# A change to a kernel

A Trainium2 kernel in Tile. Each change is traced through the code before it is run; then its result is given, and at the end why.

## The inputs

From the reference program:

~~~python
D_MODEL = 1024
BATCH = 1
SEQ = 512
DEPTH = 1
CHUNK = 64
Q_BLOCK = 128
N_MEM = 256
HEAD_DIM = 64
A_HEADS = 4
A_QK_DIM = HEAD_DIM
A_V_DIM = 2 * HEAD_DIM
B_HEADS = 8
B_DIM = HEAD_DIM
B_LEFT_CHUNKS = 8
B_BAND = B_LEFT_CHUNKS + 1
REL_CLIP = 128
C_HEADS = 4
C_DIM = 128
D_FF = 2816
ROPE_THETA = 10000.0
EPS = 1e-6
NEG = -1e30
N_BRANCH = 3
A_Q = A_HEADS * 2 * A_QK_DIM
A_V = A_HEADS * A_V_DIM
B_W = B_HEADS * B_DIM
C_W = C_HEADS * C_DIM
BRANCH_W = 512
IN_COLS = 2 * A_Q + A_V + 3 * B_W + C_W
kernel_name = "hybrid_streaming_diff_chunk_mem_layer"
_first_inputs = setup_inputs
_narrow_inputs = setup_inputs
~~~

The reference program's inputs, by name, type and shape:

~~~text
x: float32 [1, 512, 1024]
mem: float32 [1, 256, 1024]
ffn1_norm: float32 [1, 1024]
ffn1_wg: float32 [1, 1024, 2816]
ffn1_wu: float32 [1, 1024, 2816]
ffn1_wd: float32 [1, 2816, 1024]
mix_norm: float32 [1, 1024]
w_in: float32 [1, 1024, 3584]
a_q_norm: float32 [1, 64]
a_k_norm: float32 [1, 64]
a_lambda: float32 [1, 4, 64]
a_sub_norm: float32 [1, 128]
b_q_norm: float32 [1, 64]
b_k_norm: float32 [1, 64]
b_rel_bias: float32 [1, 8, 257]
mem_norm: float32 [1, 1024]
w_mem_kv: float32 [1, 1024, 1024]
c_q_norm: float32 [1, 128]
c_k_norm: float32 [1, 128]
w_gate: float32 [1, 1024, 3072]
b_gate: float32 [1, 3072]
w_branch: float32 [1, 3, 512, 1024]
w_out: float32 [1, 1024, 1024]
ffn2_norm: float32 [1, 1024]
ffn2_wg: float32 [1, 1024, 2816]
ffn2_wu: float32 [1, 1024, 2816]
ffn2_wd: float32 [1, 2816, 1024]
final_norm: float32 [1, 1024]
~~~

## The kernel

This version passes the check below.

~~~python
import math
from contextlib import ExitStack
import numpy as np
import concourse.bass as bass
import concourse.tile as tile
from concourse import mybir
from concourse.masks import make_identity
from concourse._compat import with_exitstack
F32 = mybir.dt.float32
F32R = mybir.dt.float32r
AF = mybir.ActivationFunctionType
ALU = mybir.AluOpType
AX = mybir.AxisListType
PSUM = bass.MemoryType.PSUM
P = 128
D = 1024
S = 512
NT = S // P
ND = D // P
DFF = 2816
NF = DFF // P
NM = 256
NMT = NM // P
EPS = 1e-6
NEG = -1e30
LAMBDA_INIT = 0.8 - 0.6 * math.exp(-0.3 * 0)
C_SCALE = 128 ** -0.5
@with_exitstack
def layer_kernel(ctx: ExitStack, tc: tile.TileContext, a: dict, out: bass.AP):
    nc = tc.nc
    base = ctx.enter_context(tc.tile_pool(name="base", bufs=1))
    pp = ctx.enter_context(tc.tile_pool(name="pp", bufs=1, space=PSUM, reuse_waits="tile"))
    BANKS = {"s": 2, "g": 2, "p": 1, "o": 1, "t": 2}
    def f32(ap):
        return ap.bitcast(F32)
    def bank(tag):
        return pp.tile([P, 512], F32, tag=tag, name="ps_" + tag, bufs=BANKS[tag])
    turn = [0]
    def pair():
        tags = (("s", "s"), ("g", "g"), ("p", "o"))[turn[0] % 3]
        turn[0] += 1
        return [bank(t) for t in tags]
    def buf4k(name):
        return base.tile([P, 1024], F32, tag="raw", name=name, bufs=5)
    def split(raw, hi, lo):
        nc.scalar.copy(out=hi, in_=raw)
        nc.vector.tensor_tensor(out=lo, in0=raw, in1=f32(hi), op=ALU.subtract)
    def load(src, n):
        raw = buf4k("wraw")[:, :n]
        dst = raw
        if len(src.shape) == 3:
            dst = raw.rearrange("p (a b) -> p a b", a=src.shape[1])
        nc.sync.dma_start(out=dst, in_=src)
        return raw
    def weight(src, n):
        raw = load(src, n)
        hi = base.tile([P, 1024], F32R, tag="whi", name="whi", bufs=4)[:, :n]
        lo = base.tile([P, 1024], F32R, tag="wlo", name="wlo", bufs=4)[:, :n]
        split(raw, hi, lo)
        return hi, lo
    def mm3(ps, st, mv, first, last):
        nc.tensor.matmul(ps, lhsT=st[0], rhs=mv[0], start=first, stop=False)
        nc.tensor.matmul(ps, lhsT=st[0], rhs=mv[1], start=False, stop=False)
        return nc.tensor.matmul(ps, lhsT=st[1], rhs=mv[0], start=False, stop=last)
    def tiny(name, n=8, bufs=4):
        return base.tile([P, 8], F32, tag="y_" + name, name=name, bufs=bufs)[:, :n]
    def rsqrt(ms, who=""):
        n = ms.shape[-1]
        rs = tiny("rs" + who, n)
        nc.gpsimd.tensor_tensor(out=rs, in0=ms, in1=mhalf[:, :n], op=ALU.pow)
        return rs
    def rsqrt_mean(ss, n, inv, who):
        ms = tiny("ms" + who, n)
        nc.vector.tensor_scalar(out=ms, in0=ss, scalar1=inv, scalar2=EPS, op0=ALU.mult, op1=ALU.add)
        return rsqrt(ms, who)
    def load_gain(name):
        g = buf4k("gain")
        nc.sync.dma_start(out=g, in_=a[name].partition_broadcast(P))
        return g
    def square_half(src, dump, ss):
        nc.scalar.activation(out=dump, in_=src, func=AF.Square, scale=1.0 / 32.0, accum_out=ss)
    def norm_half(xn, src, rs, gain, dh):
        d = slice(dh * 512, dh * 512 + 512)
        nc.vector.scalar_tensor_tensor(out=xn[:, d], in0=src[:, d], scalar=rs, in1=gain[:, d],
                                       op0=ALU.mult, op1=ALU.mult)
    def transpose_half(xn, hh, hl, t, dh):
        ps = bank("t")
        for k in range(4):
            c = (dh * 4 + k) * P
            nc.tensor.transpose(ps[:, k * P:(k + 1) * P], xn[:, c:c + P], ident)
        cols = slice(t * P, (t + 1) * P)
        split(ps.rearrange("p (k t) -> p k t", k=4), hh[:, dh * 4:dh * 4 + 4, cols], hl[:, dh * 4:dh * 4 + 4, cols])
    def norm_T(src, ss, gain, h, t):
        ms = tiny("ms", 1)
        nc.vector.tensor_scalar(out=ms, in0=ss[:, 0:1], scalar1=EPS, scalar2=ss[:, 1:2], op0=ALU.add, op1=ALU.add)
        rs = rsqrt(ms)
        xn = buf4k("xn")
        for dh in range(2):
            norm_half(xn, src, rs, gain, dh)
            transpose_half(xn, h[0], h[1], t, dh)
    def rows_T(src, gain, h, t):
        ss = tiny("ss", 2)
        dump = buf4k("sq")
        for dh in range(2):
            d = slice(dh * 512, dh * 512 + 512)
            square_half(src[:, d], dump[:, d], ss[:, dh:dh + 1])
        norm_T(src, ss, gain, h, t)
    def new_hT():
        hh = base.tile([P, ND, S], F32R, tag="hh", name="hh")
        hl = base.tile([P, ND, S], F32R, tag="hl", name="hl")
        return hh, hl
    x_dram = nc.dram_tensor("x_mid", (S, D), F32, kind="Internal").ap()
    x_sb = base.tile([P, NT, D], F32, tag="xy", name="x_sb")
    x_v = a["x"].rearrange("(t p) d -> p t d", p=P)
    for t in range(NT):
        nc.sync.dma_start(out=x_sb[:, t, :], in_=x_v[:, t, :])
        if t == 0:
            gain1 = load_gain("ffn1_norm")
    ident = base.tile([P, P], F32, name="ident")
    make_identity(nc, ident)
    identr = base.tile([P, P], F32R, name="identr")
    nc.vector.tensor_copy(out=identr, in_=ident)
    mhalf = base.tile([P, 8], F32, name="mhalf")
    nc.vector.memset(mhalf, -0.5)
    def add_product(x_sb, stat, nk, w, scale, after=None):
        chunks = [(k, min(2, nk - k)) for k in range(0, nk, 2)]
        ntail = 3
        sss = {}
        for dh in range(2):
            d = slice(dh * 512, dh * 512 + 512)
            acc = pair() + pair()
            def chunk(c):
                k0, n = c
                src = w[k0 * P:(k0 + n) * P, d].rearrange("(k p) d -> p k d", p=P)
                return weight(src, n * 512)
            def mms(t, c, wc):
                k0, n = c
                for k in range(n):
                    mm3(acc[t], stat(k0 + k, t), (wc[0][:, k * 512:k * 512 + 512], wc[1][:, k * 512:k * 512 + 512]),
                        k0 + k == 0, k0 + k == nk - 1)
            for c in chunks[:-ntail]:
                wc = chunk(c)
                for t in range(NT):
                    mms(t, c, wc)
            rest = [(c, chunk(c)) for c in chunks[-ntail:]]
            for t in range(NT):
                for c, wc in rest:
                    mms(t, c, wc)
                nc.vector.scalar_tensor_tensor(out=x_sb[:, t, d], in0=acc[t], scalar=scale, in1=x_sb[:, t, d],
                                               op0=ALU.mult, op1=ALU.add)
                if after:
                    if dh == 0:
                        sss[t] = tiny("sst", 2)
                    square_half(x_sb[:, t, d], acc[t], sss[t][:, dh:dh + 1])
                    if dh == 1:
                        after(t, sss[t])
    def ffn(pre, x_sb, h, after, between=None):
        w1 = a[pre + "_w1"]
        wd = a[pre + "_wd"]
        hh, hl = h
        nf = NF // 2
        with tc.tile_pool(name=pre, bufs=1, reuse_waits="tile") as fp:
            for half in range(2):
                f0 = half * nf
                gt = []
                def up_mm(ps, w, c0, c1):
                    for k in range(ND):
                        o = slice(k * P, (k + 1) * P)
                        mm3(ps[:, c0:c1], (w[0][:, o], w[1][:, o]), (hh[:, k, c0:c1], hl[:, k, c0:c1]),
                            k == 0, k == ND - 1)
                def finish(ps_g, ps_u):
                    sg = fp.tile([P, S], F32, tag="sg", name="sg", bufs=2)
                    nc.scalar.activation(out=sg, in_=ps_g, func=AF.Silu)
                    pr = fp.tile([P, S], F32, tag="pr", name="pr", bufs=2)
                    nc.vector.tensor_tensor(out=pr, in0=sg, in1=ps_u, op=ALU.mult)
                    gh = fp.tile([P, S], F32R, tag="gh", name="gh", bufs=nf)
                    gl = fp.tile([P, S], F32R, tag="gl", name="gl", bufs=nf)
                    split(pr, gh, gl)
                    gt.append((gh, gl))
                ft = 0
                while ft < nf:
                    group = 2 if half == 0 and ft == 0 else 1
                    ws, pss = [], []
                    for i in range(group):
                        ws.append([weight(w1[f0 + ft + i, j], 1024) for j in range(2)])
                        pss.append(pair())
                    for c0, c1 in [(0, 256), (256, 512)] if group == 2 else [(0, 512)]:
                        for i in range(group):
                            for j in range(2):
                                up_mm(pss[i][j], ws[i][j], c0, c1)
                    for i in range(group):
                        finish(*pss[i])
                    ft += group
                def stat(k, t):
                    return tuple(g[:, t * P:(t + 1) * P] for g in gt[k])
                add_product(x_sb, stat, nf, wd[f0 * P:(f0 + nf) * P, :], 0.5, after if half else None)
                if half == 0 and between:
                    between()
    memp = tc.tile_pool(name="memp", bufs=1, reuse_waits="tile")
    mem_pool = memp.__enter__()
    mT = [mem_pool.tile([P, ND, NM], F32R, name=n) for n in ("mh", "ml")]
    def mem_rows():
        gain = load_gain("mem_norm")
        for t in range(NMT):
            mt = buf4k("mt")
            nc.sync.dma_start(out=mt, in_=a["mem"][t * P:(t + 1) * P, :])
            rows_T(mt, gain, mT, t)
    h1 = new_hT()
    for t in range(NT):
        rows_T(x_sb[:, t, :], gain1, h1, t)
    mix_in = {}
    def row_mix(t, ss):
        if t == 0:
            mix_in["g"] = load_gain("mix_norm")
            mix_in["h"] = new_hT()
        norm_T(x_sb[:, t, :], ss, mix_in["g"], mix_in["h"], t)
        nc.sync.dma_start(out=x_dram[t * P:(t + 1) * P, :], in_=x_sb[:, t, :])
    ffn("ffn1", x_sb, h1, row_mix, between=mem_rows)
    h2 = mix_in["h"]
    def heads(ap, n):
        return ap.rearrange("p (h d) -> p h d", h=n)
    def mem_product(c0):
        acc = [bank("s") for _ in range(NMT)]
        for c in range(4):
            w = weight(a["w_mem_kv"][c * 256:(c + 1) * 256, c0:c0 + 512].rearrange("(k p) n -> p k n", p=P), 1024)
            for t in range(NMT):
                for j in range(2):
                    k, o = 2 * c + j, slice(j * 512, j * 512 + 512)
                    mm3(acc[t], tuple(m[:, k, t * P:(t + 1) * P] for m in mT), (w[0][:, o], w[1][:, o]),
                        k == 0, k == ND - 1)
        return acc
    mk_ps = mem_product(0)
    mk_raw = []
    for t in range(NMT):
        mk = buf4k("mk")
        nc.scalar.copy(out=mk[:, 0:512], in_=mk_ps[t])
        mk_raw.append(mk)
    mv_ps = mem_product(512)
    mv = base.tile([P, NMT, 512], F32, tag="kx", name="mv", bufs=2)
    for t in range(NMT):
        nc.scalar.copy(out=mv[:, t, :], in_=mv_ps[t])
    memp.__exit__(None, None, None)
    y_sb = base.tile([P, ND, S], F32, tag="xy", name="y_sb")
    mix = tc.tile_pool(name="mix", bufs=1, reuse_waits="tile")
    mp = mix.__enter__()
    def bcast(name, src, n):
        g = mp.tile([P, n], F32, name=name)
        nc.sync.dma_start(out=g, in_=src.partition_broadcast(P))
        return g
    gcq = bcast("gcq", a["c_q_norm"], 128)
    gck = bcast("gck", a["c_k_norm"], 128)
    gsub = bcast("gsub", a["a_sub_norm"], 128)
    nc.vector.tensor_scalar(out=gsub, in0=gsub, scalar1=1.0 - LAMBDA_INIT, scalar2=None, op0=ALU.mult)
    gb = mp.tile([P, 2, 64], F32, name="gb")
    ga = mp.tile([P, 2, 64], F32, name="ga")
    for g, pre in ((ga, "a"), (gb, "b")):
        nc.sync.dma_start(out=g[:, 0, :], in_=a[pre + "_q_norm"].partition_broadcast(P))
        nc.sync.dma_start(out=g[:, 1, :], in_=a[pre + "_k_norm"].partition_broadcast(P))
        nc.vector.tensor_scalar(out=g[:, 0, :], in0=g[:, 0, :], scalar1=0.125, scalar2=None, op0=ALU.mult)
    cg = mp.tile([P, NT, 2, 64], F32, name="cg")
    sg = mp.tile([P, NT, 2, 64], F32, name="sg")
    rope = a["rope"].rearrange("(t p) c j -> p t c j", p=P)
    for c in range(2):
        nc.sync.dma_start(out=cg[:, :, c, :], in_=rope[:, :, 0, :])
        nc.sync.dma_start(out=sg[:, :, c, :], in_=rope[:, :, 1, :])
        nc.gpsimd.tensor_tensor(out=cg[:, :, c, :], in0=cg[:, :, c, :],
                                in1=ga[:, c, :].unsqueeze(1).broadcast_to([P, NT, 64]), op=ALU.mult)
        for hf in range(2):
            o, i = slice(hf * 32, hf * 32 + 32), slice(32 - hf * 32, 64 - hf * 32)
            nc.gpsimd.tensor_tensor(out=sg[:, :, c, o], in0=sg[:, :, c, o],
                                    in1=ga[:, c, i].unsqueeze(1).broadcast_to([P, NT, 32]), op=ALU.mult)
    la = mp.tile([P, 2, 2, 64], F32, tag="y2", name="la", bufs=2)
    nc.sync.dma_start(out=la, in_=a["a_lambda"].rearrange("(u v) d -> u v d", u=2).partition_broadcast(P))
    lp = mp.tile([P, 2, 64], F32, tag="yb", name="lp", bufs=2)
    nc.vector.tensor_tensor(out=lp, in0=la[:, :, 0, :], in1=la[:, :, 1, :], op=ALU.mult)
    le = mp.tile([P, 4], F32, name="le")
    nc.vector.tensor_reduce(out=le[:, 0:2], in_=lp, axis=AX.X, op=ALU.add)
    nc.scalar.activation(out=le[:, 0:2], in_=le[:, 0:2], func=AF.Exp)
    nlam = le[:, 2:3]
    nc.vector.tensor_scalar(out=nlam, in0=le[:, 1:2], scalar1=-LAMBDA_INIT, scalar2=le[:, 0:1],
                            op0=ALU.add, op1=ALU.subtract)
    hb = mp.tile([P, 24], F32, name="hb")
    with nc.allow_non_contiguous_dma(reason="3072 words, once"):
        nc.sync.dma_start(out=hb, in_=a["b_gate"].rearrange("(n p) -> p n", p=P))
    nc.vector.tensor_scalar(out=hb, in0=hb, scalar1=0.5, scalar2=None, op0=ALU.mult)
    def head_norm(src, dst, sq):
        nh, hd = src.shape[1], src.shape[2]
        nc.scalar.activation(out=sq, in_=src, func=AF.Square)
        ss = tiny("hss", nh)
        nc.vector.tensor_reduce(out=ss, in_=sq, axis=AX.X, op=ALU.add)
        rs = rsqrt_mean(ss, nh, 1.0 / hd, "h")
        nc.vector.tensor_tensor(out=dst, in0=src, in1=rs.unsqueeze(2).broadcast_to([P, nh, hd]), op=ALU.mult)
    def p_tile(name):
        return mp.tile([P, 512], F32, tag="p", name=name, bufs=4)
    def pT_tile(name):
        return mp.tile([P, 512], F32, tag="pT", name=name, bufs=2)
    def norm4(src):
        yn, sq = p_tile("yn"), pT_tile("sq")
        head_norm(heads(src, 4), heads(yn, 4), heads(sq, 4))
        return yn
    def heads_T(yn, gain, hi, lo, t):
        v = heads(yn, 4)
        nc.vector.tensor_tensor(out=v, in0=v, in1=gain.unsqueeze(1).broadcast_to([P, 4, 128]), op=ALU.mult)
        ps = bank("t")
        for h in range(4):
            nc.tensor.transpose(ps[:, h * P:(h + 1) * P], v[:, h, :], ident)
        cols = slice(t * P, (t + 1) * P)
        split(heads(ps, 4), hi[:, :, cols], lo[:, :, cols])
    def proj_rows(ps, chunks, t, n):
        cols = slice(t * P, (t + 1) * P)
        for k in range(ND):
            w = chunks[k // 2]
            o = slice((k % 2) * n, (k % 2) * n + n)
            mm3(ps[:, :n], (h2[0][:, k, cols], h2[1][:, k, cols]), (w[0][:, o], w[1][:, o]), k == 0, k == ND - 1)
            yield
    def new_oT(name):
        return (mp.tile([P, 4, S], F32R, tag="oh", name=name + "h", bufs=2),
                mp.tile([P, 4, S], F32R, tag="ol", name=name + "l", bufs=2))
    mkT = [base.tile([P, 4, NM], F32R, tag="w4", name=n, bufs=2) for n in ("mkh", "mkl")]
    for t in range(NMT):
        heads_T(norm4(mk_raw[t][:, 0:512]), gck, *mkT, t)
    def p_transposed(pt, n):
        ps = bank("t")
        for j in range(n):
            nc.tensor.transpose(ps[:, j * P:(j + 1) * P], pt[:, j * P:(j + 1) * P], ident)
        pT = pT_tile("pT")
        nc.scalar.copy(out=pT[:, :n * P], in_=ps[:, :n * P])
        return pT
    class MemStep:
        cq = new_oT("cq")
        ws = [weight(a["w_in"][c * 256:(c + 1) * 256, 3072:3584].rearrange("(k p) n -> p k n", p=P), 1024)
              for c in range(4)]
        def __init__(self, i):
            self.i = i
            self.qs = slice(i * P, (i + 1) * P)
        def proj(self):
            ps = bank("p")
            yield from proj_rows(ps, self.ws, self.i, 512)
            self.yn = norm4(ps)
        def qt(self):
            heads_T(self.yn, gcq, *self.cq, self.i)
        def sc(self):
            ch, cl = self.cq
            qs = self.qs
            self.sum = tiny("sum", 4)
            self.pts = []
            for hp in range(2):
                s_ps = bank("s")
                sv = heads(s_ps, 2)
                for j in range(2):
                    h = 2 * hp + j
                    mm3(sv[:, j, :], (ch[:, h, qs], cl[:, h, qs]), (mkT[0][:, h, :], mkT[1][:, h, :]), True, True)
                nm = tiny("nm", 2)
                nc.vector.tensor_reduce(out=nm, in_=sv, axis=AX.X, op=ALU.max, negate=True)
                nc.vector.tensor_scalar(out=nm, in0=nm, scalar1=C_SCALE, scalar2=None, op0=ALU.mult)
                pt = p_tile("p")
                for j in range(2):
                    h = 2 * hp + j
                    nc.scalar.activation(out=heads(pt, 2)[:, j, :], in_=sv[:, j, :], func=AF.Exp, scale=C_SCALE,
                                         bias=nm[:, j:j + 1], accum_out=self.sum[:, h:h + 1])
                self.pts.append(pt)
        def pt(self):
            self.pT = [p_transposed(pt, 4) for pt in self.pts]
        def pv(self):
            self.o = bank("o")
            for hp, pT in enumerate(self.pT):
                for j in range(4):
                    h, m = 2 * hp + j // NMT, j % NMT
                    hs = slice(h * P, (h + 1) * P)
                    nc.tensor.matmul(self.o[:, hs], lhsT=pT[:, j * P:(j + 1) * P], rhs=mv[:, m, hs],
                                     start=m == 0, stop=m == NMT - 1)
            nc.vector.reciprocal(out=self.sum, in_=self.sum)
            self.ot_sb = p_tile("ot")
            nc.vector.tensor_tensor(out=heads(self.ot_sb, 4), in0=heads(self.o, 4),
                                    in1=self.sum.unsqueeze(2).broadcast_to([P, 4, P]), op=ALU.mult)
        def ot(self):
            ps = bank("t")
            for h in range(4):
                nc.tensor.transpose(ps[:, h * P:(h + 1) * P], self.ot_sb[:, h * P:(h + 1) * P], ident)
            split(heads(ps, 4), oc[0][:, :, self.qs], oc[1][:, :, self.qs])
    class Unit:
        def __init__(self, u, oT):
            self.u, self.isa, self.oT = u, u < 4, oT
            self.ws = None
        def start(self):
            self.ws = [weight(a["w_u"][self.u, c], 768) for c in range(4)]
            self.qk = mp.tile([P, 4, S], F32R, tag="qk", name="qk", bufs=2)
            self.kx = base.tile([P, 2, S], F32R, tag="kx", name="kx", bufs=2)
            self.v = mp.tile([P, NT, P], F32, tag="vt", name="vt", bufs=2)
            if not self.isa:
                self.wb = base.tile([P, 2, 512], F32, tag="w4", name="wb", bufs=2)
                for c in range(2):
                    nc.sync.dma_start(out=self.wb[:, c, :], in_=a["relb"][(self.u - 4) * 2 + c])
                nc.gpsimd.memset(self.wb[0:64, :, 448:512], NEG)
    class UnitStep:
        def __init__(self, unit, i):
            self.un, self.i = unit, i
            self.qs = slice(i * P, (i + 1) * P)
        def proj(self):
            un, t = self.un, self.i
            if t == 0:
                un.start()
            ps = bank("p")
            yield from proj_rows(ps, un.ws, t, 384)
            nc.scalar.copy(out=un.v[:, t, :], in_=ps[:, 256:384])
            yn = mp.tile([P, 4, 64], F32, tag="ynu", name="ynu", bufs=2)
            sq = mp.tile([P, 4, 64], F32, tag="squ", name="squ", bufs=2)
            head_norm(heads(ps[:, 0:256], 4), yn, sq)
            y2 = mp.tile([P, 4, 64], F32, tag="y2", name="y2", bufs=2)
            yq, y2q = (v.rearrange("p (g c) d -> p g c d", g=2) for v in (yn, y2))
            def rep(tab):
                return tab.unsqueeze(2).broadcast_to([P, 2, 2, tab.shape[-1]])
            if un.isa:
                yb = mp.tile([P, 4, 64], F32, tag="yb", name="yb", bufs=2)
                ybq = yb.rearrange("p (g c) d -> p g c d", g=2)
                for hf in range(2):
                    o, i = slice(hf * 32, hf * 32 + 32), slice(32 - hf * 32, 64 - hf * 32)
                    nc.vector.tensor_tensor(out=ybq[:, :, :, o], in0=yq[:, :, :, i], in1=rep(sg[:, t, :, o]), op=ALU.mult)
                nc.vector.tensor_tensor(out=y2q, in0=yq, in1=rep(cg[:, t, :, :]), op=ALU.mult)
                nc.vector.tensor_tensor(out=y2, in0=y2, in1=yb, op=ALU.add)
            else:
                nc.vector.tensor_tensor(out=y2q, in0=yq, in1=rep(gb), op=ALU.mult)
            hl = mp.tile([P, 4, 3, 64], F32R, tag="hl3", name="hl3", bufs=2)
            nc.scalar.copy(out=hl[:, :, 0, :], in_=y2)
            nc.scalar.copy(out=hl[:, 2:4, 2, :], in_=y2[:, 2:4, :])
            nc.vector.tensor_tensor(out=hl[:, :, 1, :], in0=y2, in1=f32(hl[:, :, 0, :]), op=ALU.subtract)
            self.hl = hl
        def qt(self):
            un, hl, qs = self.un, self.hl, self.qs
            p1 = bank("t")
            for c in range(4):
                nc.tensor.transpose(p1[:, c * P:(c + 1) * P].bitcast(F32R),
                                    hl[:, c, 0:2, :].rearrange("p a b -> p (a b)"), identr)
            nc.scalar.copy(out=un.qk[:, :, qs], in_=heads(p1, 4))
            p2 = bank("t")
            for c in range(2):
                nc.tensor.transpose(p2[:, c * P:(c + 1) * P].bitcast(F32R),
                                    hl[:, 2 + c, 1:3, :].rearrange("p a b -> p (a b)"), identr)
            nc.vector.tensor_copy(out=un.kx[:, :, qs], in_=heads(p2[:, 0:256], 2))
        def sc(self):
            un, i, qs = self.un, self.i, self.qs
            nk = (i + 1) * P
            self.pts = []
            self.sum = tiny("sum", 2)
            for c in range(2):
                s_ps = bank("s")
                q = un.qk[:, c, qs]
                for j, k in enumerate((un.qk[:, 2 + c, :nk], un.kx[:, c, :nk])):
                    out_ = s_ps[:, :nk]
                    if i == 0:
                        k, out_ = k.unsqueeze(1).broadcast_to([P, 2, P]), heads(s_ps[:, :256], 2)
                    nc.tensor.matmul(out_, lhsT=q, rhs=k, start=j == 0, stop=j == 1)
                pt = p_tile("p")[:, :nk]
                self.pts.append(pt)
                nm = tiny("nm", 1)
                src = s_ps[:, :nk]
                if un.isa:
                    nc.vector.memset(s_ps[0:64, nk - 64:nk], NEG)
                else:
                    nc.vector.tensor_tensor(out=pt, in0=src, in1=un.wb[:, c, 512 - nk:512], op=ALU.add)
                    src = pt
                nc.vector.tensor_reduce(out=nm, in_=src, axis=AX.X, op=ALU.max, negate=True)
                nc.scalar.activation(out=pt, in_=src, func=AF.Exp, bias=nm, accum_out=self.sum[:, c:c + 1])
            self.rr = tiny("rr", 2)
            nc.vector.reciprocal(out=self.rr, in_=self.sum)
            if un.isa:
                cf = tiny("cf", 1)
                nc.vector.tensor_scalar(out=cf, in0=self.rr[:, 1:2], scalar1=self.sum[:, 0:1], scalar2=nlam,
                                        op0=ALU.mult, op1=ALU.mult)
                p0, p1 = self.pts
                nc.vector.scalar_tensor_tensor(out=p0, in0=p1, scalar=cf, in1=p0, op0=ALU.mult, op1=ALU.add)
                self.pts = [p0]
        def pt(self):
            self.pT = [p_transposed(pt, self.i + 1) for pt in self.pts]
        def pv(self):
            un, i = self.un, self.i
            self.o = o = bank("o")
            for c, pT in enumerate(self.pT):
                vs = slice(0, 128) if un.isa else slice(c * 64, c * 64 + 64)
                for j in range(i + 1):
                    nc.tensor.matmul(o[:, vs], lhsT=pT[:, j * P:(j + 1) * P], rhs=un.v[:, j, vs],
                                     start=j == 0, stop=j == i)
            self.ot_sb = ot = mp.tile([P, P], F32, tag="ot", name="ot", bufs=4)
            o, rr = o[:, 0:P], self.rr
            if un.isa:
                ss = tiny("oss", 1)
                nc.scalar.activation(out=ot, in_=o, func=AF.Square, scale=rr[:, 0:1], accum_out=ss)
                rs = rsqrt_mean(ss, 1, 1.0 / P, "o")
                nc.vector.tensor_tensor(out=rs, in0=rs, in1=rr[:, 0:1], op=ALU.mult)
                nc.vector.scalar_tensor_tensor(out=ot, in0=o, scalar=rs, in1=gsub, op0=ALU.mult, op1=ALU.mult)
            else:
                nc.vector.tensor_tensor(out=heads(ot, 2), in0=heads(o, 2),
                                        in1=rr.unsqueeze(2).broadcast_to([P, 2, 64]), op=ALU.mult)
        def ot(self):
            un = self.un
            ps = self.o[:, P:2 * P]
            nc.tensor.transpose(ps, self.ot_sb, ident)
            split(ps, un.oT[0][:, un.u % 4, self.qs], un.oT[1][:, un.u % 4, self.qs])
    def gate_pieces(n, oT, done=None):
        for d in range(ND):
            g_ps = bank("g")
            for piece in range(2):
                raw = load(a["w_gb"][n, d, piece], 768)
                hi = mp.tile([P, 768], F32R, tag="fh", name="fh", bufs=2)
                lo = mp.tile([P, 768], F32R, tag="fl", name="fl", bufs=2)
                split(raw, hi, lo)
                for j in range(6):
                    k = piece * 6 + j
                    w = (hi[:, j * P:(j + 1) * P], lo[:, j * P:(j + 1) * P])
                    if k < ND:
                        mm3(g_ps, w, (h2[0][:, k, :], h2[1][:, k, :]), k == 0, k == ND - 1)
                        if k == ND - 1:
                            gt = mp.tile([P, S], F32, tag="gt", name="gt", bufs=2)
                            nc.scalar.activation(out=gt, in_=g_ps, func=AF.Tanh, scale=0.5,
                                                 bias=hb[:, n * ND + d:n * ND + d + 1])
                            b_ps = bank("g")
                    else:
                        k -= ND
                        mm3(b_ps, w, (oT[0][:, k, :], oT[1][:, k, :]), k == 0, k == 3)
                    if j < 5:
                        yield
                if piece:
                    y = y_sb[:, d, :]
                    if n == 2:
                        nc.vector.scalar_tensor_tensor(out=y, in0=gt, scalar=1.0, in1=b_ps, op0=ALU.add, op1=ALU.mult)
                    else:
                        nc.vector.scalar_tensor_tensor(out=gt, in0=gt, scalar=1.0, in1=b_ps, op0=ALU.add, op1=ALU.mult)
                        nc.gpsimd.tensor_tensor(out=y, in0=y, in1=gt, op=ALU.add)
                    if done:
                        done(d)
                yield
    def advance(gen, n):
        for _ in range(n):
            next(gen, None)
    oc = new_oT("oc")
    todo = {k: [] for k in ("qt", "sc", "pt", "pv", "ot")}
    def due(stage):
        steps, todo[stage] = todo[stage], []
        after = {"qt": "sc", "sc": "pt", "pt": "pv", "pv": "ot"}.get(stage)
        for st in steps:
            getattr(st, stage)()
            if after:
                todo[after].append(st)
    def run(step, fill=None):
        pr = step.proj()
        if fill is None:
            advance(pr, 2)
            due("qt")
            advance(pr, 1)
            due("ot")
            due("pt")
            advance(pr, 2)
            due("pv")
            advance(pr, 1)
            due("sc")
            advance(pr, 3)
        else:
            advance(pr, 2)
            due("qt")
            advance(pr, 2)
            due("ot")
            due("sc")
            advance(pr, 5)
            advance(fill, 3)
            due("pt")
            advance(fill, 2)
            due("pv")
            advance(fill, 1)
        todo["qt"].append(step)
    with tc.manual_schedule(engines={mybir.EngineType.PE}):
        for i in range(NT):
            run(MemStep(i))
        oa = new_oT("oa")
        fill = gate_pieces(2, oc)
        for u in range(4):
            un = Unit(u, oa)
            for i in range(NT):
                run(UnitStep(un, i), fill)
        ob = new_oT("ob")
        fill = gate_pieces(0, oa)
        for u in range(4, 8):
            un = Unit(u, ob)
            for i in range(NT):
                run(UnitStep(un, i), fill)
    yT = []
    def y_done(d):
        if d == 0:
            yT.append(new_oT("y"))
        if d == 4:
            yT.append([mp.tile([P, 4, S], F32R, tag="qk", name=n, bufs=2) for n in ("yh", "yl")])
        yh, yl = (v[:, d % 4, :] for v in yT[d // 4])
        nc.scalar.mul(out=yh, in_=y_sb[:, d, :], mul=0.5)
        nc.vector.scalar_tensor_tensor(out=yl, in0=y_sb[:, d, :], scalar=0.5, in1=f32(yh),
                                       op0=ALU.mult, op1=ALU.subtract)
    fill = gate_pieces(1, ob, y_done)
    with tc.manual_schedule(engines={mybir.EngineType.PE}):
        due("qt")
        advance(fill, 2)
        due("ot")
        due("sc")
        advance(fill, 3)
        due("pt")
        advance(fill, 2)
        due("pv")
        advance(fill, 1)
        due("ot")
        for _ in fill:
            pass
    x_sb = base.tile([P, NT, D], F32, tag="xy", name="x_sb")
    for t in range(NT):
        nc.sync.dma_start(out=x_sb[:, t, :], in_=x_dram[t * P:(t + 1) * P, :])
    ffn_in = {}
    def row_ffn(t, ss):
        if t == 0:
            ffn_in["g"] = load_gain("ffn2_norm")
            ffn_in["h"] = new_hT()
        norm_T(x_sb[:, t, :], ss, ffn_in["g"], ffn_in["h"], t)
    add_product(x_sb, lambda k, t: tuple(v[:, k % 4, t * P:(t + 1) * P] for v in yT[k // 4]), ND, a["w_out"], 1.0,
                row_ffn)
    mix.__exit__(None, None, None)
    gf = []
    def row_out(t, ss):
        if t == 0:
            gf.append(load_gain("final_norm"))
        ms = tiny("ms", 1)
        nc.vector.tensor_scalar(out=ms, in0=ss[:, 0:1], scalar1=EPS, scalar2=ss[:, 1:2], op0=ALU.add, op1=ALU.add)
        rs = rsqrt(ms)
        xn = buf4k("xn")
        for dh in range(2):
            d = slice(dh * 512, dh * 512 + 512)
            norm_half(xn, x_sb[:, t, :], rs, gf[0], dh)
            nc.sync.dma_start(out=out[t * P:(t + 1) * P, d], in_=xn[:, d])
    ffn("ffn2", x_sb, ffn_in["h"], row_out)
def _rope_table():
    half = 32
    inv = np.float32(10000.0) ** (-np.arange(half, dtype=np.float32) / np.float32(half))
    ang = np.arange(S, dtype=np.float32)[:, None] * inv.astype(np.float32)[None, :]
    c, s = np.cos(ang).astype(np.float32), np.sin(ang).astype(np.float32)
    return np.ascontiguousarray(np.stack([np.concatenate([c, c], 1), np.concatenate([-s, s], 1)], 1))
def _layout(inputs):
    f = {k: np.asarray(v) for k, v in inputs.items()}
    c = np.ascontiguousarray
    r = {"x": c(f["x"][0]), "mem": c(f["mem"][0]), "rope": _rope_table()}
    for k in ("ffn1_norm", "mix_norm", "a_q_norm", "a_k_norm", "a_lambda", "a_sub_norm", "b_q_norm", "b_k_norm",
              "mem_norm", "w_mem_kv", "c_q_norm", "c_k_norm", "b_gate", "w_out", "ffn2_norm", "final_norm", "w_in",
              "ffn1_wd", "ffn2_wd"):
        r[k] = c(f[k][0])
    for pre in ("ffn1", "ffn2"):
        w = np.stack([f[pre + "_wg"][0], f[pre + "_wu"][0]])
        w = w.reshape(2, ND, P, NF, P).transpose(3, 0, 2, 1, 4)
        r[pre + "_w1"] = c(w).reshape(NF, 2, P, ND * P)
    w = f["w_in"][0][:, :3072].reshape(4, 2, P, 2, 3, 4, P)
    w = w.transpose(3, 5, 0, 2, 1, 4, 6)
    r["w_u"] = c(w).reshape(8, 4, P, 768)
    w = f["w_gate"][0].reshape(ND, P, 3, ND, P).transpose(2, 3, 1, 0, 4)
    b = f["w_branch"][0].reshape(3, 4, P, ND, P).transpose(0, 3, 2, 1, 4)
    w = np.concatenate([w, b], axis=3).reshape(3, ND, P, 2, 768)
    r["w_gb"] = c(w.transpose(0, 1, 3, 2, 4))
    idx = np.minimum(np.arange(P)[:, None] - np.arange(512)[None, :] + 384, 128) + 128
    r["relb"] = c(f["b_rel_bias"][0][:, idx])
    return r
def kernel(**inputs):
    import concourse.bacc as bacc
    from concourse.bass_utils import run_bass_kernel_spmd
    nc = bacc.Bacc("TRN2", target_bir_lowering=False, num_devices=1, dynamic_dma_scratch_size=1024)
    arrays, aps = {}, {}
    for name, v in _layout(inputs).items():
        arrays[f"in_{name}"] = v
        aps[name] = nc.dram_tensor(f"in_{name}", v.shape, mybir.dt.from_np(v.dtype), kind="ExternalInput").ap()
    out = nc.dram_tensor("out", (S, D), F32, kind="ExternalOutput").ap()
    with tile.TileContext(nc, schedule_with_timeline_sim=True) as tc:
        layer_kernel(tc, aps, out)
    r = run_bass_kernel_spmd(nc, [arrays], core_ids=[0])
    return r.results[0]["out"].reshape(1, S, D)
~~~

## The check

Each version is built for the chip and then run in the instruction-level simulator with its race detector on. The run must end, and the outputs must be finite and agree with the reference within bounds. A version can fail by a data race, a semaphore race, a deadlock, NaN or inf, wrong values, a read of memory that it has not written, or a refusal by the build. The simulator fills memory that was never written with NaN and refuses most reads of bytes that still belong to an earlier tile. Tile gives a tile its slot at its first write; tiles of one tag take their slots in the order in which the code first writes them, while other ready work may be reordered; a deadlock over slots is found when the kernel is built. The race detector takes semaphore waits and drains, with what follows from them, as order. Queue order serves between TensorE's matmuls and transposes, except in the row-tile case below; on another engine it does not order a compute instruction's write after an earlier compute instruction's read, whatever the distance. It also counts as data races, when nothing orders them, two engines on one PSUM bank and 32-partition quadrant, reads included; two matmuls from different row tiles of one tiling mode into one bank and quadrant; and two Pool instructions in which different Q7 cores both read or both write the same 16 partitions, the cores being counted from each operand's start partition. A wait on an engine's compute instruction covers its earlier compute instructions. Most reads of SBUF or PSUM bytes last written under another tensor's name are refused, padding included.

## Change 1, to the kernel above

~~~diff
--- before.py
+++ after.py
@@ -23,6 +23,7 @@
 NMT = NM // P
 EPS = 1e-6
 NEG = -1e30
+AHEAD = 600
 LAMBDA_INIT = 0.8 - 0.6 * math.exp(-0.3 * 0)
 C_SCALE = 128 ** -0.5
 @with_exitstack
@@ -271,7 +272,7 @@
                                     in1=ga[:, c, i].unsqueeze(1).broadcast_to([P, NT, 32]), op=ALU.mult)
     la = mp.tile([P, 2, 2, 64], F32, tag="y2", name="la", bufs=2)
     nc.sync.dma_start(out=la, in_=a["a_lambda"].rearrange("(u v) d -> u v d", u=2).partition_broadcast(P))
-    lp = mp.tile([P, 2, 64], F32, tag="yb", name="lp", bufs=2)
+    lp = mp.tile([P, 2, 64], F32, tag="yb", name="lp", bufs=1)
     nc.vector.tensor_tensor(out=lp, in0=la[:, :, 0, :], in1=la[:, :, 1, :], op=ALU.mult)
     le = mp.tile([P, 4], F32, name="le")
     nc.vector.tensor_reduce(out=le[:, 0:2], in_=lp, axis=AX.X, op=ALU.add)
@@ -295,17 +296,20 @@
     def pT_tile(name):
         return mp.tile([P, 512], F32, tag="pT", name=name, bufs=2)
     def norm4(src):
-        yn, sq = p_tile("yn"), pT_tile("sq")
+        yn = mp.tile([P, 512], F32, tag="fh", name="yn", bufs=2)
+        sq = mp.tile([P, 512], F32, tag="gt", name="sq", bufs=2)
         head_norm(heads(src, 4), heads(yn, 4), heads(sq, 4))
         return yn
-    def heads_T(yn, gain, hi, lo, t):
+    def split_heads(ps, dst, cols):
+        for h in range(4):
+            split(ps[:, h * P:(h + 1) * P], dst[h][0][:, cols], dst[h][1][:, cols])
+    def heads_T(yn, gain, dst, cols):
         v = heads(yn, 4)
         nc.vector.tensor_tensor(out=v, in0=v, in1=gain.unsqueeze(1).broadcast_to([P, 4, 128]), op=ALU.mult)
         ps = bank("t")
         for h in range(4):
             nc.tensor.transpose(ps[:, h * P:(h + 1) * P], v[:, h, :], ident)
-        cols = slice(t * P, (t + 1) * P)
-        split(heads(ps, 4), hi[:, :, cols], lo[:, :, cols])
+        split_heads(ps, dst, cols)
     def proj_rows(ps, chunks, t, n):
         cols = slice(t * P, (t + 1) * P)
         for k in range(ND):
@@ -314,11 +318,12 @@
             mm3(ps[:, :n], (h2[0][:, k, cols], h2[1][:, k, cols]), (w[0][:, o], w[1][:, o]), k == 0, k == ND - 1)
             yield
     def new_oT(name):
-        return (mp.tile([P, 4, S], F32R, tag="oh", name=name + "h", bufs=2),
-                mp.tile([P, 4, S], F32R, tag="ol", name=name + "l", bufs=2))
+        return (mp.tile([P, S], F32R, tag="oh", name=name + "h", bufs=9),
+                mp.tile([P, S], F32R, tag="ol", name=name + "l", bufs=9))
     mkT = [base.tile([P, 4, NM], F32R, tag="w4", name=n, bufs=2) for n in ("mkh", "mkl")]
     for t in range(NMT):
-        heads_T(norm4(mk_raw[t][:, 0:512]), gck, *mkT, t)
+        heads_T(norm4(mk_raw[t][:, 0:512]), gck, [(mkT[0][:, h, :], mkT[1][:, h, :]) for h in range(4)],
+                slice(t * P, (t + 1) * P))
     def p_transposed(pt, n):
         ps = bank("t")
         for j in range(n):
@@ -327,20 +332,20 @@
         nc.scalar.copy(out=pT[:, :n * P], in_=ps[:, :n * P])
         return pT
     class MemStep:
-        cq = new_oT("cq")
+        cq = [new_oT("cq") for _ in range(4)]
         ws = [weight(a["w_in"][c * 256:(c + 1) * 256, 3072:3584].rearrange("(k p) n -> p k n", p=P), 1024)
               for c in range(4)]
         def __init__(self, i):
             self.i = i
             self.qs = slice(i * P, (i + 1) * P)
         def proj(self):
-            ps = bank("p")
+            ps = bank("g")
             yield from proj_rows(ps, self.ws, self.i, 512)
-            self.yn = norm4(ps)
+            with tc.high_priority(offset=AHEAD):
+                self.yn = norm4(ps)
         def qt(self):
-            heads_T(self.yn, gcq, *self.cq, self.i)
+            heads_T(self.yn, gcq, self.cq, self.qs)
         def sc(self):
-            ch, cl = self.cq
             qs = self.qs
             self.sum = tiny("sum", 4)
             self.pts = []
@@ -349,7 +354,7 @@
                 sv = heads(s_ps, 2)
                 for j in range(2):
                     h = 2 * hp + j
-                    mm3(sv[:, j, :], (ch[:, h, qs], cl[:, h, qs]), (mkT[0][:, h, :], mkT[1][:, h, :]), True, True)
+                    mm3(sv[:, j, :], tuple(v[:, qs] for v in self.cq[h]), (mkT[0][:, h, :], mkT[1][:, h, :]), True, True)
                 nm = tiny("nm", 2)
                 nc.vector.tensor_reduce(out=nm, in_=sv, axis=AX.X, op=ALU.max, negate=True)
                 nc.vector.tensor_scalar(out=nm, in0=nm, scalar1=C_SCALE, scalar2=None, op0=ALU.mult)
@@ -370,14 +375,14 @@
                     nc.tensor.matmul(self.o[:, hs], lhsT=pT[:, j * P:(j + 1) * P], rhs=mv[:, m, hs],
                                      start=m == 0, stop=m == NMT - 1)
             nc.vector.reciprocal(out=self.sum, in_=self.sum)
-            self.ot_sb = p_tile("ot")
+            self.ot_sb = mp.tile([P, 512], F32, tag="fl", name="ot", bufs=2)
             nc.vector.tensor_tensor(out=heads(self.ot_sb, 4), in0=heads(self.o, 4),
                                     in1=self.sum.unsqueeze(2).broadcast_to([P, 4, P]), op=ALU.mult)
         def ot(self):
             ps = bank("t")
             for h in range(4):
                 nc.tensor.transpose(ps[:, h * P:(h + 1) * P], self.ot_sb[:, h * P:(h + 1) * P], ident)
-            split(heads(ps, 4), oc[0][:, :, self.qs], oc[1][:, :, self.qs])
+            split_heads(ps, oc, self.qs)
     class Unit:
         def __init__(self, u, oT):
             self.u, self.isa, self.oT = u, u < 4, oT
@@ -402,28 +407,29 @@
                 un.start()
             ps = bank("p")
             yield from proj_rows(ps, un.ws, t, 384)
-            nc.scalar.copy(out=un.v[:, t, :], in_=ps[:, 256:384])
-            yn = mp.tile([P, 4, 64], F32, tag="ynu", name="ynu", bufs=2)
-            sq = mp.tile([P, 4, 64], F32, tag="squ", name="squ", bufs=2)
-            head_norm(heads(ps[:, 0:256], 4), yn, sq)
-            y2 = mp.tile([P, 4, 64], F32, tag="y2", name="y2", bufs=2)
-            yq, y2q = (v.rearrange("p (g c) d -> p g c d", g=2) for v in (yn, y2))
-            def rep(tab):
-                return tab.unsqueeze(2).broadcast_to([P, 2, 2, tab.shape[-1]])
-            if un.isa:
-                yb = mp.tile([P, 4, 64], F32, tag="yb", name="yb", bufs=2)
-                ybq = yb.rearrange("p (g c) d -> p g c d", g=2)
-                for hf in range(2):
-                    o, i = slice(hf * 32, hf * 32 + 32), slice(32 - hf * 32, 64 - hf * 32)
-                    nc.vector.tensor_tensor(out=ybq[:, :, :, o], in0=yq[:, :, :, i], in1=rep(sg[:, t, :, o]), op=ALU.mult)
-                nc.vector.tensor_tensor(out=y2q, in0=yq, in1=rep(cg[:, t, :, :]), op=ALU.mult)
-                nc.vector.tensor_tensor(out=y2, in0=y2, in1=yb, op=ALU.add)
-            else:
-                nc.vector.tensor_tensor(out=y2q, in0=yq, in1=rep(gb), op=ALU.mult)
-            hl = mp.tile([P, 4, 3, 64], F32R, tag="hl3", name="hl3", bufs=2)
-            nc.scalar.copy(out=hl[:, :, 0, :], in_=y2)
-            nc.scalar.copy(out=hl[:, 2:4, 2, :], in_=y2[:, 2:4, :])
-            nc.vector.tensor_tensor(out=hl[:, :, 1, :], in0=y2, in1=f32(hl[:, :, 0, :]), op=ALU.subtract)
+            with tc.high_priority(offset=AHEAD):
+                nc.scalar.copy(out=un.v[:, t, :], in_=ps[:, 256:384])
+                yn = mp.tile([P, 4, 64], F32, tag="ynu", name="ynu", bufs=2)
+                sq = mp.tile([P, 4, 64], F32, tag="squ", name="squ", bufs=1)
+                head_norm(heads(ps[:, 0:256], 4), yn, sq)
+                y2 = mp.tile([P, 4, 64], F32, tag="y2", name="y2", bufs=2)
+                yq, y2q = (v.rearrange("p (g c) d -> p g c d", g=2) for v in (yn, y2))
+                def rep(tab):
+                    return tab.unsqueeze(2).broadcast_to([P, 2, 2, tab.shape[-1]])
+                if un.isa:
+                    yb = mp.tile([P, 4, 64], F32, tag="yb", name="yb", bufs=1)
+                    ybq = yb.rearrange("p (g c) d -> p g c d", g=2)
+                    for hf in range(2):
+                        o, i = slice(hf * 32, hf * 32 + 32), slice(32 - hf * 32, 64 - hf * 32)
+                        nc.vector.tensor_tensor(out=ybq[:, :, :, o], in0=yq[:, :, :, i], in1=rep(sg[:, t, :, o]), op=ALU.mult)
+                    nc.vector.tensor_tensor(out=y2q, in0=yq, in1=rep(cg[:, t, :, :]), op=ALU.mult)
+                    nc.vector.tensor_tensor(out=y2, in0=y2, in1=yb, op=ALU.add)
+                else:
+                    nc.vector.tensor_tensor(out=y2q, in0=yq, in1=rep(gb), op=ALU.mult)
+                hl = mp.tile([P, 4, 3, 64], F32R, tag="hl3", name="hl3", bufs=2)
+                nc.scalar.copy(out=hl[:, :, 0, :], in_=y2)
+                nc.scalar.copy(out=hl[:, 2:4, 2, :], in_=y2[:, 2:4, :])
+                nc.vector.tensor_tensor(out=hl[:, :, 1, :], in0=y2, in1=f32(hl[:, :, 0, :]), op=ALU.subtract)
             self.hl = hl
         def qt(self):
             un, hl, qs = self.un, self.hl, self.qs
@@ -480,7 +486,7 @@
                 for j in range(i + 1):
                     nc.tensor.matmul(o[:, vs], lhsT=pT[:, j * P:(j + 1) * P], rhs=un.v[:, j, vs],
                                      start=j == 0, stop=j == i)
-            self.ot_sb = ot = mp.tile([P, P], F32, tag="ot", name="ot", bufs=4)
+            self.ot_sb = ot = mp.tile([P, P], F32, tag="ot", name="ot", bufs=2)
             o, rr = o[:, 0:P], self.rr
             if un.isa:
                 ss = tiny("oss", 1)
@@ -495,7 +501,7 @@
             un = self.un
             ps = self.o[:, P:2 * P]
             nc.tensor.transpose(ps, self.ot_sb, ident)
-            split(ps, un.oT[0][:, un.u % 4, self.qs], un.oT[1][:, un.u % 4, self.qs])
+            split(ps, un.oT[0][:, self.qs], un.oT[1][:, self.qs])
     def gate_pieces(n, oT, done=None):
         for d in range(ND):
             g_ps = bank("g")
@@ -516,7 +522,7 @@
                             b_ps = bank("g")
                     else:
                         k -= ND
-                        mm3(b_ps, w, (oT[0][:, k, :], oT[1][:, k, :]), k == 0, k == 3)
+                        mm3(b_ps, w, oT[k], k == 0, k == 3)
                     if j < 5:
                         yield
                 if piece:
@@ -532,78 +538,102 @@
     def advance(gen, n):
         for _ in range(n):
             next(gen, None)
-    oc = new_oT("oc")
-    todo = {k: [] for k in ("qt", "sc", "pt", "pv", "ot")}
-    def due(stage):
-        steps, todo[stage] = todo[stage], []
-        after = {"qt": "sc", "sc": "pt", "pt": "pv", "pv": "ot"}.get(stage)
-        for st in steps:
-            getattr(st, stage)()
-            if after:
-                todo[after].append(st)
-    def run(step, fill=None):
+    oc = [new_oT("oc") for _ in range(4)]
+    nxt = {"qt": "sc", "sc": "pt", "pt": "pv", "pv": "ot"}
+    todo = {(kind, stage): [] for kind in "cu" for stage in ("qt", "sc", "pt", "pv", "ot")}
+    now = [0]
+    def due(kind, stage, lag=0, most=NT):
+        steps = todo[kind, stage]
+        while most and steps and steps[0].born + lag <= now[0]:
+            st = steps.pop(0)
+            most -= 1
+            with tc.high_priority(offset=AHEAD):
+                getattr(st, stage)()
+            if stage in nxt:
+                todo[kind, nxt[stage]].append(st)
+    def born(kind, step):
+        step.born = now[0]
+        todo[kind, "qt"].append(step)
+        now[0] += 1
+    def run_mem(step):
         pr = step.proj()
-        if fill is None:
-            advance(pr, 2)
-            due("qt")
-            advance(pr, 1)
-            due("ot")
-            due("pt")
-            advance(pr, 2)
-            due("pv")
-            advance(pr, 1)
-            due("sc")
-            advance(pr, 3)
-        else:
-            advance(pr, 2)
-            due("qt")
-            advance(pr, 2)
-            due("ot")
-            due("sc")
-            advance(pr, 5)
-            advance(fill, 3)
-            due("pt")
-            advance(fill, 2)
-            due("pv")
-            advance(fill, 1)
-        todo["qt"].append(step)
-    with tc.manual_schedule(engines={mybir.EngineType.PE}):
-        for i in range(NT):
-            run(MemStep(i))
-        oa = new_oT("oa")
-        fill = gate_pieces(2, oc)
-        for u in range(4):
-            un = Unit(u, oa)
-            for i in range(NT):
-                run(UnitStep(un, i), fill)
-        ob = new_oT("ob")
-        fill = gate_pieces(0, oa)
-        for u in range(4, 8):
-            un = Unit(u, ob)
-            for i in range(NT):
-                run(UnitStep(un, i), fill)
+        advance(pr, 6)
+        due("c", "qt")
+        advance(pr, 3)
+        born("c", step)
+    def run_both(step):
+        pr = step.proj()
+        advance(pr, 2)
+        due("u", "qt", 1)
+        due("u", "pv", 2)
+        due("c", "qt")
+        advance(pr, 2)
+        due("u", "sc", 1)
+        due("c", "pt")
+        advance(pr, 2)
+        due("u", "ot", 2)
+        advance(pr, 3)
+        due("c", "pv")
+        due("c", "sc", most=1)
+        due("c", "ot")
+        due("u", "pt", 1)
+        born("u", step)
+    def run(step, fill):
+        pr = step.proj()
+        advance(pr, 2)
+        due("u", "qt", 1)
+        due("u", "pv", 2)
+        due("c", "pt")
+        advance(pr, 2)
+        due("u", "sc", 1)
+        advance(pr, 5)
+        due("u", "ot", 2)
+        due("c", "pv")
+        advance(fill, 6)
+        due("c", "ot")
+        due("u", "pt", 1)
+        born("u", step)
     yT = []
     def y_done(d):
-        if d == 0:
+        if d % 4 == 0 and d:
+            yT.extend(zip(*[[v[:, j, :] for j in range(4)] for v in
+                            [mp.tile([P, 4, S], F32R, tag="qk", name=n, bufs=2) for n in ("yh", "yl")]]))
+        elif d < 4:
             yT.append(new_oT("y"))
-        if d == 4:
-            yT.append([mp.tile([P, 4, S], F32R, tag="qk", name=n, bufs=2) for n in ("yh", "yl")])
-        yh, yl = (v[:, d % 4, :] for v in yT[d // 4])
+        yh, yl = yT[d]
         nc.scalar.mul(out=yh, in_=y_sb[:, d, :], mul=0.5)
         nc.vector.scalar_tensor_tensor(out=yl, in0=y_sb[:, d, :], scalar=0.5, in1=f32(yh),
                                        op0=ALU.mult, op1=ALU.subtract)
-    fill = gate_pieces(1, ob, y_done)
+    def fillers():
+        yield from gate_pieces(2, oc)
+        yield from gate_pieces(0, oa)
+        yield from gate_pieces(1, ob, y_done)
+    oa, ob = [], []
+    fill = fillers()
     with tc.manual_schedule(engines={mybir.EngineType.PE}):
-        due("qt")
+        for i in range(NT):
+            run_mem(MemStep(i))
+        for u in range(8):
+            o = oa if u < 4 else ob
+            o.append(new_oT("o"))
+            un = Unit(u, o[u % 4])
+            for i in range(NT):
+                if u == 0:
+                    run_both(UnitStep(un, i))
+                else:
+                    run(UnitStep(un, i), fill)
         advance(fill, 2)
-        due("ot")
-        due("sc")
+        due("u", "qt", 1)
+        due("u", "pv", 2)
+        advance(fill, 2)
+        due("u", "sc", 1)
+        advance(fill, 4)
+        due("u", "ot", 2)
+        due("u", "pt", 1)
+        advance(fill, 2)
+        due("u", "pv")
         advance(fill, 3)
-        due("pt")
-        advance(fill, 2)
-        due("pv")
-        advance(fill, 1)
-        due("ot")
+        due("u", "ot")
         for _ in fill:
             pass
     x_sb = base.tile([P, NT, D], F32, tag="xy", name="x_sb")
@@ -615,7 +645,7 @@
             ffn_in["g"] = load_gain("ffn2_norm")
             ffn_in["h"] = new_hT()
         norm_T(x_sb[:, t, :], ss, ffn_in["g"], ffn_in["h"], t)
-    add_product(x_sb, lambda k, t: tuple(v[:, k % 4, t * P:(t + 1) * P] for v in yT[k // 4]), ND, a["w_out"], 1.0,
+    add_product(x_sb, lambda k, t: tuple(v[:, t * P:(t + 1) * P] for v in yT[k]), ND, a["w_out"], 1.0,
                 row_ffn)
     mix.__exit__(None, None, None)
     gf = []
~~~

### Trace

1. The diff, hunk by hunk.
 - `AHEAD = 600`, used by `tc.high_priority(offset=AHEAD)`.
 - Tag "yb" goes from 2 to 1 slots (both sites), "squ" 2 to 1, "ot" 4 to 2.
 - `norm4` takes `yn` from "fh" and `sq` from "gt". The memory step's `ot_sb` comes from "fl".
 - `new_oT` gives one `[P, S]` pair, with 9 slots each for "oh" and "ol". `cq`, `oc`, `oa`, `ob` become lists of four pairs, and `split_heads` writes `cq` and `oc` head by head.
 - `MemStep.proj` uses bank "g" instead of "p".
 - `due` gains kind, lag and most. `run_mem`, `run_both`, `run` and one chained generator `fillers` replace the old schedule.
 - `y_done` builds an eight-entry `yT`, and `add_product` indexes `yT[k]`.

2. Space. Base pool: raw 20480; whi, wlo, xy, hh, hl 5×16384 = 81920; kx 8192; w4 8192; ident, identr, mhalf 1056; 14 tiny tags × 4 × 32 = 1792. Sum 121632.
 Mix pool after: gains 2560, cg and sg 4096, y2 2048, yb 1024, le and hb 128, p 8192, pT 4096, oh and ol 36864, qk 16384, vt 4096, ynu 2048, squ 1024, hl3 6144, ot 1024, fh and fl 12288, gt 4096. Sum 106112.
 The total is 227744 bytes. The Trainium skill's SBUF page gives 224 KiB = 229376 active. With `dynamic_dma_scratch_size=1024` taken off, 228352 remain, so at most 608 bytes are free. The change adds 4096 and trims 3072, so the old total was 226720. It fits unless some other reserve is taken, and none is printed.

3. Projection generators. `proj_rows` yields 8 times, and the ninth `next` runs the epilogue. `run_mem` gives 6+3 = 9, `run_both` 2+2+2+3 = 9, `run` 2+2+5 = 9. No yield lies inside the new `with tc.high_priority` blocks, so no context stays open across other code. All epilogues run before `born`.

4. Memory steps by hand, m0 to m3 with born 0 to 3. `run_mem` 1, 2, 3 do qt of m0, m1, m2. `run_both` i=0 (now 4): qt m3, sc m0. i=1: pt m0, pv m0, sc m1, ot m0. i=2: pt, pv and ot of m1, sc m2. i=3: pt, pv and ot of m2, sc m3. u=1, i=0: pt m3, pv m3, six filler pieces, ot m3.
 Does gate 2 read `oc` before m3 writes its columns? The first six pieces are k=0..5, which read only `h2`. `oT[k]` is first read at k=8, in the ninth piece, at u=1, i=1. ot m3 comes before it.

5. Unit steps. s0 is born at 4. now=5: qt, sc, pt. now=6: pv, ot. The lags hold every unit to that pattern, so the last ot of unit 3 falls at u=4, i=1. In the tail now=36 and s3 of unit 7 has born=35. qt, sc and pt with lag 1 take s3; pv and ot with lag 2 take s2 (born 34); the final lag-0 pv and ot take s3. No step is left over.

6. Filler count. Each d yields 12, so each gate yields 96. u=1..4 consume 4×4×6 = 96, exactly gate 2. u=5..7 consume 72 of gate 0. The tail advances 2+2+4+2+3 = 13 of the remaining 24 before the last ot, so gate 1 starts after every `ob` tile is written. Gate 0 starts at u=5, when all four `oa` pairs are complete. `fillers` is lazy, and the `oa` and `ob` lists are full by the time they are indexed.

7. Do nine slots for "oh" and "ol" suffice? First writes run cq0..3, oc0..3 (ot m0 at i=1), then oa[0] (i=2): nine. oa[1] is first written at u=1, i=2; `cq` was last read by sc m3 at u=0, i=3, so four slots are free. They go to oa[1], oa[2], oa[3] and ob[0], the last at u=4, i=2. Live then: oc 4, oa 4, ob 1 = 9. ob[1] needs a slot at u=5, i=2, and gate 2 made its last `oc` read in piece 96, at the end of u=4. ob[1..3] take three, and y0 the fourth. y1..3 take `oa` slots, since gate 0 ends before gate 1. No cycle closes here.

8. Borrowed tags. "fh": each m's `yn` is consumed by the next step's qt before the next `yn`, and m3's at u=0, i=0, before any gate `hi`. "fl": `ot_sb` of m3 is live across the first six pieces, which allocate one `lo`. Two slots hold both, and ot m3 frees the first before piece 1. "gt": `sq` is dead after its reduction.
 Each tag keeps one `bufs` value, and its size is the larger tile. Every new name is written over the full extent that is then read.

9. "p" and "pT". At i=1 `u sc` writes two p tiles beside m0's two: four. pt m0 frees two before sc m1 takes two, and u pt frees the unit's. At i=2 the unit needs two while m1 holds two: four. pT: m0's two are read by pv m0 before u pt takes one; that one is read by `u pv` before `c pt`. At u=1, i=0 the same order holds.

10. Banks. "o" has one slot. `u pv` and `u ot` both come before `c pv` in `run_both` and `run`, so the unit's `self.o` is released before the memory step's bank. "g": memory projections use two slots in turn, and no gate runs until u=1. "t" and "s" are transient. The total stays at eight.

11. "kx" has two slots: `mv` and unit 0. Unit 1's `kx` is first written by qt at u=1, i=1. `mv` is last read by pv m3 at u=1, i=0, earlier in TensorE order. It closes by one step. "w4": `mkT` is last read at u=0, i=3, long before `wb` at u=4. "vt" and "qk": unit u's last pv is at unit u+1, i=1, and the slot is rewritten only by unit u+2. The yh and yl pair takes both "qk" slots after unit 7's sc.

12. `split_heads`: does ScalarE copy head h+1 while VectorE still reads head h in the same bank? The Trainium skill's PSUM page counts reads against reads on one bank and quadrant as a collision. Both reads are of one tile `ps`, and Tile serializes any same-bank pair of two engines within a tensor. Raised priority reorders only ready work, not dependencies. It closes.

13. Single slots. `yb` and `sq` are rewritten one step later, after their readers. `lp` is read by the `le` reduction before the first `yb`. Only waits get longer. "ot" with 2 slots: written in pv and read in ot of the same step.

14. `y_done`: d=0 fails `d % 4 == 0 and d` and takes `elif d < 4`; d=1..3 append; d=4 extends by four (yh, yl) pairs; d=5..7 add nothing. `yT[d]` is valid each time. `add_product` reads `v[:, t*P:(t+1)*P]` for k=0..7, matching the old content. Matmul operands stay F32R pairs of the same shapes.

15. Weighing. No ordering, value or slot fault was found. The riskiest access is the first write of ob[1] into a nine-slot tag. It is closed by `advance(fill, 6)` over u=1..4, whose 96 pieces end gate 2. The remaining risks are the margin of at most 608 bytes and the scheduler's handling of raised priority beside manual TensorE order, which no printed line shows failing. The forecast is a pass.

Verdict before the run: it passes the check (chance of passing: 83 in 100).

### Result

The version passed the check.

## Why change 1 passed

A near version deadlocked:

~~~text
DeadlockException: Deadlock detected!
Tile whi_3017 (needed by I-3019, InstTensorCopy from kernel.py::47) is waiting for a slot of tag 'whi' (without tag= or offset=, a tile's tag is its name) of pool 'base' (bufs=4); all of that tag's slots are held by whi_2946, whi_2952, whi_2958, whi_2964.
Tile wraw_3700 (needed by I-3701, InstDMACopy from kernel.py::54) is waiting for a slot of tag 'raw' of pool 'base' (bufs=5); all of that tag's slots are held by wraw_3015, wraw_3021, wraw_3027, wraw_3033, wraw_3694.
Tile wb_5413 (needed by I-5414, InstDMACopy from kernel.py::398) is waiting for a slot of tag 'w4' of pool 'base' (bufs=2); all of that tag's slots are held by mkh_2886, mkl_2887.
[cut]
~~~

From that version to this one (the hunks that bear on the fault; one other is left out):

~~~diff
--- before.py
+++ after.py
@@ -593,27 +612,27 @@
     fill = fillers()
     with tc.manual_schedule(engines={mybir.EngineType.PE}):
-        oa.append(new_oT("oa"))
-        un = Unit(0, oa[0])
         for i in range(NT):
-            run(MemStep(i))
-            run(UnitStep(un, i))
-        for u in range(1, 8):
+            run_mem(MemStep(i))
+        for u in range(8):
             o = oa if u < 4 else ob
-            o.append(new_oT("ob"))
+            o.append(new_oT("o"))
             un = Unit(u, o[u % 4])
             for i in range(NT):
-                run(UnitStep(un, i), fill)
+                if u == 0:
+                    run_both(UnitStep(un, i))
+                else:
+                    run(UnitStep(un, i), fill)
         advance(fill, 2)
-        due("qt", 1)
-        due("pv", 2)
+        due("u", "qt", 1)
+        due("u", "pv", 2)
         advance(fill, 2)
-        due("sc", 1)
+        due("u", "sc", 1)
         advance(fill, 4)
-        due("ot", 2)
-        due("pt", 1)
+        due("u", "ot", 2)
+        due("u", "pt", 1)
         advance(fill, 2)
-        due("pv", 1)
+        due("u", "pv")
         advance(fill, 3)
-        due("ot", 1)
+        due("u", "ot")
         for _ in fill:
             pass
~~~

The easiest place to break is the four-slot tags "whi" and "wlo". `MemStep.ws` fills all four slots in its class body, and every memory projection reads all four chunks, so they are freed only after the projection of `MemStep(3)`. `Unit.start` asks for four more.

The near version ran `run(MemStep(i))` and then `run(UnitStep(un, i))` inside one loop, under `manual_schedule` for PE. Unit 0's first projection therefore stood before the projections of `MemStep(1)` to `MemStep(3)`. It needed weights whose slots those later projections still held. The message shows this: whi_3017 waits on four whi tiles, numbered after mkh_2886 and mkl_2887 just as `MemStep.ws` follows `mkT` in the code: the memory weights. The unit's raw tiles (likely wraw_3015 to wraw_3033) cannot be split, so wraw_3700 waits too. wb_5413 waits on `mkT`, whose readers PE never reaches.

The passing version first runs `for i in range(NT): run_mem(MemStep(i))`. Only then does the `u` loop reach `un.start()`, so all readers of `MemStep.ws` come earlier in PE order. Scores, transposes and value products of the memory steps still mix with unit 0, but they need no "whi" slot. The deciding rule comes from the message and the code: a slot is freed only when its tile's last reader is done, and PE keeps the written order.

The trace in hindsight. Steps 4 to 11 decided the forecast by walking the new schedule against the slots of "oh", "ol", "p", "pT", "o", "kx" and "w4"; recounting gives the same numbers, including 227744 bytes and 96 pieces per gate. The trace counted the bytes of "whi", "wlo" and "raw" in step 2 but never walked their slots; the printed part of the near version's message names "whi" and "raw", beside "w4". Step 15 named the first write of ob[1] as the riskiest access, and no step closed the order of the memory projections before `un.start()`. The pass settles the two open doubts of step 15: the margin of at most 608 bytes was enough, and `tc.high_priority` beside the manual PE order built and ran in the simulator. It settles nothing about the chip.

To carry over. When a change interleaves two kinds of step under a manual TensorE order, check for each weight tag that the last reader of the held tiles comes before the first matmul that needs their slots.
